# A change to a kernel

A Trainium2 kernel in raw Bass. Each change is traced through the code before it is run; then its result is given, and at the end why.

## The inputs

From the reference program:

~~~python
D_MODEL = 2048
BATCH = 1
SEQ = 256
DEPTH = 1
HEAD_DIM = 128
N_HEADS_TOTAL = D_MODEL // HEAD_DIM
N_HEADS_A = N_HEADS_TOTAL // 2
N_HEADS_B = N_HEADS_TOTAL - N_HEADS_A
DIFF_QK_DIM = HEAD_DIM // 2
WIDTH_A = N_HEADS_A * HEAD_DIM
WIDTH_B = N_HEADS_B * HEAD_DIM
MIX_WIDTH = WIDTH_A + WIDTH_B
IN_PROJ_WIDTH = 3 * WIDTH_A + 3 * WIDTH_B
DILATED_PATTERNS = ((128, 1), (512, 4), (2048, 16))
D_FF = -(-8 * D_MODEL // (3 * 256)) * 256
ROPE_THETA = 10000.0
RMS_EPS = 1e-6
Q_BLOCK = 128
MLSTM_HEADS = 8
MLSTM_QK_DIM = 128
MLSTM_V_DIM = 256
MLSTM_QK_WIDTH = MLSTM_HEADS * MLSTM_QK_DIM
MLSTM_V_WIDTH = MLSTM_HEADS * MLSTM_V_DIM
CHUNK = 64
CONV_WIDTH = D_MODEL
CONV_GROUPS = 16
CONV_K = 3
EPS = 1e-6
SPLIT_WIDTHS = (
    MLSTM_QK_WIDTH, MLSTM_QK_WIDTH,
    MLSTM_V_WIDTH, MLSTM_V_WIDTH, MLSTM_V_WIDTH,
    MLSTM_HEADS, MLSTM_HEADS,
    CONV_WIDTH, CONV_WIDTH, CONV_WIDTH, CONV_WIDTH,
    D_MODEL, D_MODEL,
)
IN_WIDTH = sum(SPLIT_WIDTHS)
def setup_inputs(seed=0):
    out = dict(first_inputs(seed))
    for name, value in second_inputs(seed + 1).items():
        if name != "x":
            out[name + "_2"] = value
    return out
def setup_inputs(seed=0):
    import zlib
    import numpy as np
    out = dict(_drawn_inputs(seed))
    spreads = {}
    factors = {'g_pre_attn': 3.55,
     'g_out_a': 4.558,
     'lambda_q1': 4.378,
     'lambda_k1': 8.0,
     'lambda_q2': 200.0,
     'g_subln_b': 6.363,
     'g_post_attn': 3.449,
     'g_pre_ffn': 2.77,
     'g_post_ffn': 3.972,
     'norm1_w_2': 6.491,
     'b_ada_2': 5.319,
     'headnorm_w_2': 200.0,
     'lambda_k2': 3.005}
    for name, (base, spread) in spreads.items():
        noise = np.random.default_rng([zlib.crc32(name.encode()), seed]).standard_normal(out[name].shape)
        drawn = base * np.exp(spread * noise) if base else spread * noise
        out[name] = __import__('jax').numpy.asarray(drawn.astype(out[name].dtype))
    for name, factor in factors.items():
        out[name] = (out[name] * factor).astype(out[name].dtype)
    return out
~~~

## The kernel

This version passes the check below. Parts that the changes do not touch are left out, as marked.

~~~python
import math
from collections import namedtuple
from contextlib import ExitStack
import numpy as np
import concourse.bass as bass
# ... lines 6 to 11 stand in the diff
AX = mybir.AxisListType
RADD = bass.bass_isa.ReduceOp.add
P = 128
D = 2048
S = 256
NT = S // P
NK = D // P
HD = 128
NH = 8
QKD = 64
MIXW = NH * HD
D_FF = 5632
NKF = D_FF // P
MH = 8
MV = 256
GATES_AT = 8192
CONV_AT = 8208
GAB_AT = 16400
LAMBDA_INIT = 0.8 - 0.6 * math.exp(0.0)
EPS = 1e-6
BIG = 1e30
SQUARES_BOUND = 3.4028235e38 / 256
RAWS = 4
HLS = 4
OUT_BOUND = 1.9e19
ADA_CHUNKS, ADA_OF_C, ADA_FIRST = 144, 96, 32
GATE_AT = (32, 80, 128)
MOD_AT = (48, 96)
TWO_PI_1 = 6.28125
TWO_PI_2 = float(np.float32(np.floor((2 * math.pi - TWO_PI_1) * 2 ** 21) / 2 ** 21))
TWO_PI_3 = float(np.float32(2 * math.pi - TWO_PI_1 - TWO_PI_2))
ROUND = 1.5 * 2 ** 23
Q_K, V_AT, CONV, O_AT, Z_AT, GATE_B, GATE_A, PROJ_B, PROJ_A, OUT_2 = 0, 4, 8, 24, 28, 32, 36, 40, 44, 48
GROUPS_2 = 52
HALVES_2 = 8 * GROUPS_2
EVAC = 11
SWITCHES = {PROJ_B: 0, PROJ_A: 1, OUT_2: 2}
W_IN_COLS = [3072, 4096, 3584, 4608, 5120, 5632, 0, 1024, 512, 1536, 2048, 2560]
QK_GROUPS = [0, 1, 2, 3, 6, 7, 8, 9]
V_GROUPS = [4, 5, 10, 11]
W_OUT_CHUNKS = [(0, 2), (0, 3), (1, 2), (1, 3), (2, 2), (2, 3), (1, 0), (1, 1), (2, 0), (2, 1), (0, 0), (0, 1),
                (3, 0), (3, 1), (3, 2), (3, 3)]
EARLY = 4
DIRECT = (0, 1, 2, 3)
DIRECT_PAIRS = 6
ADA_BEHIND = list(range(20, 64))
ADA_ORDER = [*range(62), *range(64, 78), 62, 63, 78, 79, *range(80, 144)]
ADA_WITH_FFN = 76
UNITS_AT = 40
def first_half(h):
    if h < 8 * EARLY:
        n, g = divmod(h, EARLY)
    else:
        g, n = divmod(h, 8)
    return g, n, n == 0, n == 7
def first_bank(g):
    return 2 * g if g < EARLY else 2 * (g % 2)
def is_direct(h):
    if h >= 8 * EARLY:
        return False
    g, n, *_ = first_half(h)
    return g in DIRECT and n < DIRECT_PAIRS
def qk_turn_bank(i):
    return 3 if i < 3 else 6 if i == 3 else 4
ROPE_AT = [31, 33, 35, 37, 59, 67, 75, 83]
QK_TURN_AT = [(32, 33), (34, 35), (37, 38), (39, 40), (58, 60), (66, 68), (74, 76), (82, 84)]
def qk_turn_at(h, off):
    for i, at in enumerate(QK_TURN_AT):
        if h - off in at:
            return i, at.index(h - off)
    return None
def v_at(h):
    g, r = divmod(h - EVAC, 8)
    return V_GROUPS.index(g) if r == 0 and g in V_GROUPS else None
def unit_at(h, off):
    e, r = divmod(h - UNITS_AT - off, 2)
    return e if r == 0 and 0 <= e < 16 else None
def unit(e):
    return e // 2, 1 - e % 2
def dilated_at(h, off):
# ... lines 92 to 139 left out
class Section:
    def __init__(self, plan, name, body, n_iter, groups=0):
        self.name, self.body, self.n_iter, self.groups = name, body, n_iter, groups
        self.n_chunks = len(body)
        self.n_halves = 2 * sum(kind == "W" for kind, *_ in body)
        self.n_ada = sum(kind == "A" for kind, *_ in body)
# ... lines 146 to 160 left out
        self.before = list(plan.last)
# ... lines 162 to 193 left out
def first_body():
# ... lines 195 to 204 left out
    for c in range(16, 64):
        body.append(("W", c))
        body += [("A",)] * ADA_BEHIND.count(c)
# ... lines 208 to 236 left out
def build(nc, x, c_rows, pos_cols, smalls, lambda_q1, lambda_k1, lambda_q2, lambda_k2,
# ... lines 238 to 240 left out
    ctx = ExitStack()
    with ctx:
        ctx.enter_context(nc.allow_non_contiguous_dma(reason="256 positions as a column"))
        def sb(name, shape, dt=F32):
            return ctx.enter_context(nc.sbuf_tensor(name, shape, dt))
        def sem(name):
            return ctx.enter_context(nc.semaphore(name))
        PS = ctx.enter_context(nc.psum_tensor("PS", [P, 8, 512], F32))
        RAW = sb("RAW", [P, RAWS, 2048])
        HI = sb("HI", [P, HLS, 1024], F32R)
        LO = sb("LO", [P, HLS, 1024], F32R)
        XH = sb("XH", [P, NK, S], F32R)
        XL = sb("XL", [P, NK, S], F32R)
        X = sb("X", [P, NT, D])
        SMALLS = sb("SMALLS", [P, 514])
        COL, BCOL, IDENT, INV = SMALLS[:, 0:146], SMALLS[:, 146:290], SMALLS[:, 290:418], SMALLS[:, 418:514]
        COL2 = COL[:, 96:114]
        MOD = sb("MOD", [P, ADA_CHUNKS])
        SCALE = sb("SCALE", [P, NK])
        MIXC = sb("MIXC", [P, 2])
        ONES = sb("ONES", [P, 1])
        BIAS = sb("BIAS", [P, 2, 1024])
        C_ROW = BIAS[:].rearrange("p a b -> p (a b)")
        SMALL = sb("SMALL", [P, 224])
        WIFH = sb("WIFH", [P, NK, 16], F32R)
        WIFL = sb("WIFL", [P, NK, 16], F32R)
        READ = sb("READ", [P, 8 * EARLY])
        POSI = sb("POSI", [P, NT], I32)
        GATE_ROW = sb("GATE_ROW", [32, P])
        RF = 20880
        R = sb("R", [P, RF])
        max_dram = nc.dram_tensor("max_rows", [MH, S], F32, kind="Internal").ap()
        mod_dram = nc.dram_tensor("mod_rows", [1, len(GATE_AT) * D], F32, kind="Internal").ap()
        POSF, RSTD, SQ, MEANSQ, ROOT = (SMALL[:, n:n + 2] for n in (0, 2, 4, 6, 8))
        LDOT, LEXP, LAM = SMALL[:, 10:12], SMALL[:, 12:14], SMALL[:, 14:15]
        MCOL = SMALL[:, 16:48].rearrange("p (g u h) -> p g u h", g=2, u=NT)
        MSQ, MROOT = SMALL[:, 48:64], SMALL[:, 64:80]
        HSQ, HROOT = SMALL[:, 80:112], SMALL[:, 112:144]
        DEN_A, DEN_B = SMALL[:, 144:145], SMALL[:, 145:146]
        NEG = lambda sc, n=1: SMALL[:, 146 + sc % 8:146 + sc % 8 + n]
        DEN = lambda sc, n=1: SMALL[:, 154 + sc % 8:154 + sc % 8 + n]
        RB0 = lambda e: SMALL[:, 162 + 2 * (e % 4):164 + 2 * (e % 4)]
        RA0 = lambda i: SMALL[:, 16 + 2 * i:18 + 2 * i]
        SQG = SMALL[:, 48:56].rearrange("p (u g) -> p u g", u=NT)
        B_IF = SMALL[0:2 * MH, 176:177]
        GATE_COL = SMALL[:, 184:216]
        def region(at, *shape):
            n = int(np.prod(shape))
            assert at + n <= RF, (at, shape)
            v = R[:, at:at + n]
            if len(shape) == 2:
                return v.rearrange("p (a b) -> p a b", a=shape[0])
            if len(shape) == 3:
                return v.rearrange("p (a b c) -> p a b c", a=shape[0], b=shape[1])
            return v
        XN = region(0, NT, D)
        HT = region(4096, 4, 2 * S)
        JUNK = region(6144, 2048)
        C_ROW_2 = region(13312, 2048)
        ANG = region(16640, NT, 96)
        ANK = region(16832, NT, 96)
        LAMV = region(17120, 4, 64)
        LAMJ = region(17376, 64)
        VO = region(0, NT, 2048)
        XT = region(4096, NK, S)
        JUNKX = region(8192, 2048)
        WHOLE = region(8192, 4, 1024)
        JUNKD = region(8192, 1024)
        QT = [region(at + 1024 * n, 4, S) for at in (8192, 4096) for n in range(4)]
        PART = region(4096, NT, 512)
        MTB = region(8192, NH, S)
        GGA = region(10240, 2048)
        QKY = [region(12288 + 1024 * n, NT, 512) for n in range(2)]
        ROT = region(14336, 2, 512)
        JUNKW = region(14336, 2, 512)
        PX = region(15360, 4, 256)
        PT = region(16384, 8, 384)
        MASKA = region(19456, 384)
        MASKB = region(19840, 384)
        COS = region(20224, NT, 96)
# ... lines 321 to 326 stand in the diff
        YG = region(0, NT, D)
        FT = region(0, NKF, S)
        FG = region(11264, 2, 1024)
        QK2 = region(0, NT, 2048)
        V2 = region(4096, NT, MH * (MV + 1)).rearrange("p u (n e) -> p u n e", e=MV + 1)
        YT = region(8208, NK, S)
        CZ = region(12304, NT, 512)
        UC = region(13328, NT, 512)
        UCT = region(14352, 4, S)
        BG = region(15376, NT, 512)
        MASKM = region(16400, 384)
        MAXB = region(16784, MH, S)
        WX = region(18832, 384)
        PTM = region(19216, 384)
        ROWM = region(19600, S)[0:MH, :]
        QKT = region(19856, 512)
        CONV_Y = region(20368, 2, S)
        ROWB, ROWG, ROWE, ROWF, ROW0, ROW1 = (region(13328 + S * n, S)[0:MH if n != 1 else 2 * MH, :] for n in range(6))
        ROWR = ROWG[0:MH, :]
        WIF = region(15376, NK, 16)
        OT = region(12304, 2, NT, 512)
        GAB = region(12304, NT, 4096)
        HAT = lambda k: QK2[:, k % 4 // 2, 512 * (k // 4) + S * (k % 2):512 * (k // 4) + S * (k % 2) + S]
        GG2 = region(4096, 2048)
        NORMF = region(6144, 2048)
        POST2 = region(0, 2, NT, 512)
        JUNK2 = region(8208, 512)
        SQP = SMALL[:, 170:174].rearrange("p (u n) -> p u n", u=NT)
        SQ2 = SMALL[:, 176:184].rearrange("p (u i) -> p u i", u=NT)
        names = """small_in c_in x_in x_in_1 ms_0 root_0 rstd_0 xn_0 mixc_ready c_silu c_spread cact_ready attn_in pos_in mask_in cs_done angles_done lam_ready
            ada_step gate_ready gate_out c_2_in mod_ready first_rows hi_ready lo_ready half_used group_out
            sq_done ms_ready root_ready rstd_ready rows_normed src_t xt_out pair_t pair_out xh_ready x_ready
            act_chain dve_chain qk_out v_out qk_ready
            qk_t qt_ready s_done neg_ready exp_done t_ready scaled attn_ready r_ready pt_t pt_ready pv_done o_done oc_ready ssq_done
            head_ms head_root mix_rstd mix_ready mix_t mtb_ready part_out wo_sq wo_out y0_ready
            gg_in post_done
            f_silu f_ready f_t xs_hi xs_lo m_in wif_hi wif_lo if_done if_ready f_rows max_out max_in if_t neg_f soft_f
            sum_m en_ready if_cols mq_ready ms_done w_x w_e pm_ready mpv_done mo_done
            zb_silu conv_in conv_t conv_y conv_ready o_sig h_gated mssq m_ms m_root m_rstd z_silu
            ha_ready hat_ready gates_sig merged merge_t mt_ready rows_2 sq_2 x_normf normf_in out_ready last_ready out_done""".split()
        landed = [sem(f"landed{i}") for i in range(RAWS)]
        bias_in = [sem(f"bias_in{i}") for i in range(4)]
        s = namedtuple("Semaphores", names)(*[sem(n) for n in names])
        def wait(eng, which, value):
            if isinstance(value, int) and value <= 0:
                return
            eng.wait_ge(which, value)
        def chain(eng, which):
            count = [0]
            def link(ins):
                count[0] += 1
                ins.then_inc(which, 1)
                eng.wait_ge(which, count[0])
            return link
        FIRST_W = [it for it in secs["first"].items if it["kind"] == "W"]
        BIAS4 = BIAS[:].rearrange("p a b -> p (a b)").rearrange("p (a b) -> p a b", a=4)
        def turned_to(t, n, us):
            if t == 1 and us == (0,):
                return PS[:, 2 + n, 0:256].rearrange("p (k t) -> p k t", t=P)
            return PS[:, 4 + n % 4, :].rearrange("p (k t) -> p k t", t=S)[:, :, positions_of(us)]
        def modulated(n, us):
            return HT[:, n % 4, :].rearrange("p (k t) -> p k t", t=S)[:, :, positions_of(us)]
        def as_it_is(h):
            n, g = divmod(h, EARLY)
            return WHOLE[:, (n * len(DIRECT) + DIRECT.index(g)) % 4, :]
        def bank_of(g):
            return 2 * (g % 2)
        def left(g):
            return secs["second"].group(0, g) + 1
        def stationary(g, n):
            if g == PROJ_A:
                return QK2[:, n % 2, 512 * (n // 2):512 * (n // 2) + 512].rearrange("p (k t) -> p k t", t=S)
            return YT[:, 2 * n:2 * n + 2, :]
        block = ctx.enter_context(nc.Block())
        @block.sync
        def _(sp):
            def load(sec, it, chunk):
                sp.dma_start(RAW[:, it["slot"], :], chunk).then_inc(landed[it["slot"]], 16)
            def ada_dma(sec, it):
                load(sec, it, w_mod[ADA_ORDER[sec.ada_chunk(0, it["ada"])]])
# ... lines 407 to 437 left out
            for it in sec.items:
                g, k = it["what"]
                _, at = source_of(g)
                if k == 0 and g < PROJ_B:
                    if g >= 4:
                        sp.wait_ge(s.group_out, left(g - 4))
                    sp.dma_start(BIAS4[:, g % 4, :], b_in_2[0:1, at:at + 512].to_broadcast([P, 512]))\
# ... lines 445 to 453 left out
        def _(pool):
            def gate_rows(n, rows):
# ... lines 456 to 459 left out
                pool.dma_start(rows, v.to_broadcast([P, D])).then_inc(s.gg_in, 16)
            pool.wait_ge(s.half_used, 26)
            for n, v in enumerate((lambda_q1, lambda_k1, lambda_q2, lambda_k2)):
                pool.dma_start(LAMV[:, n, :], v.to_broadcast([P, QKD])).then_inc(s.attn_in, 16)
# ... lines 464 to 468 left out
            pool.dma_start(C_ROW_2, c_rows[1:2, :].to_broadcast([P, D])).then_inc(s.c_2_in, 16)
# ... lines 470 to 479 left out
            for n in range(MH):
                pool.dma_start(MAXB[:, n, :], max_dram[n:n + 1, :].to_broadcast([P, S])).then_inc(s.max_in, 16)
            pool.wait_ge(s.hat_ready, 4)
            gate_rows(2, GG2)
            pool.dma_start(NORMF, normf_w_2[None, :].to_broadcast([P, D])).then_inc(s.normf_in, 16)
        @block.scalar
        def _(act):
            link = chain(act, s.act_chain)
            def hi_half(sec, i, it, hf):
# ... lines 489 to 497 left out
                act.activation(HI[:, (it["half"] + hf) % HLS, :], whole, ACT.Copy).then_inc(s.hi_ready, 1)
# ... lines 499 to 552 left out
            act.wait_ge(s.dve_chain, 1)
            act.activation(SMALL[:, 175:176], ONES[:, 0:1], ACT.Silu)
            act.wait_ge(s.c_in, 16)
            act.wait_ge(s.dve_chain, 3)
# ... lines 557 to 935 left out
        def _(pe):
            def products(ready, slot, slot_k, bank_of, first, last, rows=range(NT)):
                pe.wait_ge(s.hi_ready, ready)
                for u in rows:
                    xh, xl = (v[:, slot_k, u * P:(u + 1) * P] for v in (XH, XL))
                    for x in (xh, xl):
                        for cc in range(2):
                            pe.matmul(PS[:, bank_of(u, cc), :], x, HI[:, slot, cc * 512:(cc + 1) * 512],
                                      start=first and x is xh, stop=False)
                pe.wait_ge(s.lo_ready, ready)
                for u in rows:
                    for cc in range(2):
                        m = pe.matmul(PS[:, bank_of(u, cc), :], XH[:, slot_k, u * P:(u + 1) * P],
                                      LO[:, slot, cc * 512:(cc + 1) * 512], start=False, stop=last)
                return m
            def narrow_high(sec, h, n, bank, start, us):
                pe.wait_ge(s.hi_ready, sec.half(0, h) + 1)
                for kk in range(2):
                    hi = HI[:, h % HLS, kk * 512:(kk + 1) * 512]
                    for u in us:
                        rows = slice(u * P, (u + 1) * P)
                        pe.matmul(PS[:, bank + u, :], XH[:, 2 * n + kk, rows], hi, start=start and kk == 0, stop=False)
                        pe.matmul(PS[:, bank + u, :], XL[:, 2 * n + kk, rows], hi, start=False, stop=False)
            def narrow_low(sec, h, n, bank, stop, us):
                pe.wait_ge(s.lo_ready, sec.half(0, h) + 1)
                for kk in range(2):
                    lo = LO[:, h % HLS, kk * 512:(kk + 1) * 512]
                    for u in us:
                        m = pe.matmul(PS[:, bank + u, :], XH[:, 2 * n + kk, u * P:(u + 1) * P], lo, start=False,
                                      stop=stop and kk == 1)
                if 1 in us:
                    m.then_inc(s.half_used, 1)
                return m
            def narrow(sec, h, n, bank, start, stop, us=range(NT)):
                narrow_high(sec, h, n, bank, start, us)
                return narrow_low(sec, h, n, bank, stop, us)
            def narrow_direct(sec, h, n, bank, start, stop):
                pe.wait_ge(s.hi_ready, sec.half(0, h) + 1)
                for kk in range(2):
                    for u in range(NT):
                        m = pe.matmul(PS[:, bank + u, :], XT[:, 2 * n + kk, u * P:(u + 1) * P],
                                      as_it_is(h)[:, kk * 512:(kk + 1) * 512], start=start and kk == 0,
                                      stop=stop and kk == 1)
                m.then_inc(s.half_used, 1)
            def down_products():
                sec = secs["down"]
                bank = lambda hf: lambda u, cc: 4 * u + 2 * hf + cc
                for k in range(2):
                    pe.wait_ge(s.xs_lo, k + 1)
                    for hf in range(2):
                        products(sec.half(0, 2 * k + hf) + 1, 2 * k + hf, k, bank(hf), k == 0, False, (1,))
                pe.wait_ge(s.f_ready, 11)
                for k in range(2):
                    for hf in range(2):
                        products(sec.half(0, 2 * k + hf) + 1, 2 * k + hf, k, bank(hf), k == 0, False, (0,)).then_inc(s.half_used, 1)
                for it in sec.items:
                    if it["kind"] != "W" or it["what"][0] < 2:
                        continue
                    k = it["what"][0]
                    pe.wait_ge(s.xs_lo, k + 1)
                    if k == NKF - 2:
                        pe.wait_ge(s.xs_lo, NKF)
                        for u in range(NT):
                            for n in range(4):
                                h = it["half"] + n
                                m = products(sec.half(0, h) + 1, h % HLS, (k + n // 2) % 4, bank(n % 2), False, n >= 2, (u,))
                                if u == 1:
                                    m.then_inc(s.half_used, 1)
                            if u == 0:
                                m.then_inc(s.first_rows, 1)
                        break
                    for hf in range(2):
                        h = it["half"] + hf
                        products(sec.half(0, h) + 1, h % HLS, k % 4, bank(hf), False, False).then_inc(s.half_used, 1)
            def turn(u, k):
                at = (k % 2) * S + u * P
                return pe.transpose(PS[:, k // 2, at:at + P], XN[:, u, k * P:(k + 1) * P], IDENT[:])
            def turn_pair(t, n, us, rows):
                pe.wait_ge(s.rows_normed, rows)
                if n >= 4:
                    pe.wait_ge(s.pair_out, turn_no(t, n - 4, 1))
                for kk in range(2):
                    for i, u in enumerate(us):
                        m = pe.transpose(turned_to(t, n, us)[:, kk, i * P:(i + 1) * P], XN[:, u, (2 * n + kk) * P:(2 * n + kk + 1) * P],
                                         IDENT[:])
                m.then_inc(s.pair_t, 1)
            def keep_busy(bank, count):
                for _ in range(count):
                    pe.transpose(PS[:, bank, 384:512], IDENT[:], IDENT[:])
# ... lines 1025 to 1030 stand in the diff
            for n in range(2):
# ... lines 1032 to 1038 stand in the diff
            for k in range(NK):
                turn(0, k)
            pe.wait_ge(s.rows_normed, 1)
            for k in range(NK):
                m = turn(1, k)
# ... lines 1044 to 1050 stand in the diff
                wait(pe, s.o_done, used[0])
            sec = secs["first"]
            def qk_turn(i, t):
                pe.wait_ge(s.qk_ready, i + 1)
                if i == 0:
                    pe.wait_ge(s.qk_out, 2)
                wait(pe, s.qt_ready, 2 * i + t)
                for kk in range(2):
                    for u in range(NT):
                        cols = slice((2 * t + kk) * P, (2 * t + kk + 1) * P)
                        m = pe.transpose(PS[:, qk_turn_bank(i), kk * S + u * P:kk * S + (u + 1) * P], QKY[i % 2][:, u, cols], IDENT[:])
                m.then_inc(s.qk_t, 1)
            def unit_score(e):
                head, u = unit(e)
                j, rows, nk = head // 2, slice(QKD * (head % 2), QKD * (head % 2) + QKD), P * (u + 1)
                pe.wait_ge(s.qt_ready, 7 + j // 2)
                if e == 0:
                    pe.wait_ge(s.qk_out, 3)
                wait(pe, s.neg_ready, e)
                for m in range(2):
                    ins = pe.matmul(PS[:, 5, m * S:m * S + nk], QT[2 * m][rows, j, u * P:(u + 1) * P], QT[2 * m + 1][rows, j, 0:nk],
                                    start=True, stop=True, skip_group_check=True)
                ins.then_inc(s.s_done, 1)
            def unit_turn(e):
                u = unit(e)[1]
                pe.wait_ge(s.attn_ready, e + 1)
                pe.wait_ge(s.qt_ready, 8)
                wait(pe, s.pt_ready, e)
                for kk in range(u + 1):
                    m = pe.transpose(PS[:, 6, kk * P:(kk + 1) * P], PX[:, 2 * e % 4, kk * P:(kk + 1) * P], IDENT[:])
                m.then_inc(s.pt_t, 1)
            def unit_pv(e):
                head, u = unit(e)
                at = 1024 + head * HD
                pe.wait_ge(s.v_out, 1 + head // 4)
                pe.wait_ge(s.pt_ready, e + 1)
                bank_7_free()
                used[0] += 1
                for kk in range(u + 1):
                    m = pe.matmul(PS[:, 7, 0:HD], PT[:, 6 + e % 2, kk * P:(kk + 1) * P], VO[:, kk, at:at + HD], start=kk == 0,
                                  stop=kk == u)
                m.then_inc(s.pv_done, 1)
            def dilated_score(i):
                pe.wait_ge(s.qt_ready, (12 if i < 4 else 16) - (i % 4 < 2))
                pe.wait_ge(s.neg_ready, 16 + i)
                q, k = QT[4 + i // 4 * 2], QT[5 + i // 4 * 2]
                for u in range(NT):
                    nk = P * (u + 1)
                    m = pe.matmul(PS[:, 5, u * P:u * P + nk], q[:, i % 4, u * P:(u + 1) * P], k[:, i % 4, 0:nk], start=True,
                                  stop=True, skip_group_check=True)
                m.then_inc(s.s_done, 1)
            def dilated_turn(i):
                pe.wait_ge(s.exp_done, 32 + 2 * i + 2)
                pe.wait_ge(s.pt_ready, 16 + i)
                for u in range(NT):
                    for kk in range(u + 1):
                        m = pe.transpose(PS[:, 6, (u + kk) * P:(u + kk + 1) * P], PX[:, 2 * i % 4 + u, kk * P:(kk + 1) * P], IDENT[:])
                m.then_inc(s.pt_t, 1)
            def dilated_pv(i):
                at = i * HD
                pe.wait_ge(s.v_out, 3 + i // 4)
                pe.wait_ge(s.pt_ready, 16 + i + 1)
                bank_7_free()
                used[0] += 1
                for u in range(NT):
                    for kk in range(u + 1):
                        m = pe.matmul(PS[:, 7, u * HD:(u + 1) * HD], PT[:, i, (u + kk) * P:(u + kk + 1) * P], VO[:, kk, at:at + HD],
                                      start=kk == 0, stop=kk == u, skip_group_check=True)
                m.then_inc(s.pv_done, 1)
            def mixb_turn(t):
                pe.wait_ge(s.mix_ready, t + 1)
                pe.wait_ge(s.qt_ready, 16)
                wait(pe, s.mtb_ready, t)
                for kk in range(2):
                    at = 1024 + (2 * t + kk) * HD
                    for u in range(NT):
                        m = pe.transpose(PS[:, 4, kk * S + u * P:kk * S + (u + 1) * P], VO[:, u, at:at + HD], IDENT[:])
                m.then_inc(s.mix_t, 1)
            def mixa_turn(b):
                pe.wait_ge(s.mix_ready, 5 + b)
# ... lines 1131 to 1160 left out
            for h in range(sec.n_halves):
                if h < 96:
                    g, n, start, stop = first_half(h)
                    bank = first_bank(g)
# ... lines 1165 to 1176 left out
                else:
                    g, k = W_OUT_CHUNKS[(h - 96) // 2]
                    n = 2 * k + h % 2
                    bank = 2 if h // 4 in (25, 27, 29) else 0
# ... lines 1181 to 1193 left out
                if h == sec.n_halves - 4:
                    for i in range(4):
                        m = narrow(sec, h + i, n + i, bank, False, i == 3, (0,))
                    m.then_inc(s.first_rows, 1)
                if is_direct(h):
                    narrow_direct(sec, h, n, bank, start, stop)
                else:
                    narrow(sec, h, n, bank, start, stop, (1,) if h >= sec.n_halves - 4 else range(NT))
# ... lines 1202 to 1325 left out
        def _(dve):
            link = chain(dve, s.dve_chain)
            def split_half(sec, i, it, hf):
# ... lines 1329 to 1335 left out
                dve.tensor_tensor(LO[:, slot, :], RAW[:, it["slot"], hf * 1024:(hf + 1) * 1024],
                                  HI[:, slot, :].bitcast(F32), ALU.subtract).then_inc(s.lo_ready, 1)
# ... lines 1338 to 1432 left out
            def to_ffn():
                out_gain(3, 3, 0)
                mean_square(0, SQG[:, 0, :])
                rstd(0, ROOT_OUT[0][0])
                dve.wait_ge(s.wo_out, 4)
                residual_piece(VO, 0, 0)
                residual_piece(VO, 0, 1)
                first_split(secs["ffn"], 0)
                dve.wait_ge(s.sq_done, 4)
                mean_square(0, SQP[:, 0, :])
                rstd(0, ROOT_ROWS[0][0])
                normed_rows((0,), slice(0, 256))
                dve.wait_ge(s.wo_sq, 8)
                mean_square(1, SQG[:, 1, :])
                out_gain(3, 3, 1)
                rstd(1, ROOT_OUT[0][1])
                dve.wait_ge(s.wo_out, 5)
                residual_piece(VO, 1, 0)
                turned_low(0, 0, (0,))
                residual_piece(VO, 1, 1)
                first_split(secs["ffn"], 1)
                dve.wait_ge(s.sq_done, 6)
                mean_square(1, SQP[:, 1, :])
                rstd(1, ROOT_ROWS[0][1])
                normed_rows((1,), slice(0, 256))
                normed_rows(range(NT), slice(256, 512))
                turned_low(0, 0, (1,))
                normed_rows(range(NT), slice(512, 1024))
                turned_low(0, 1, (0, 1))
                first_split(secs["ffn"], 2)
                normed_rows(range(NT), slice(1024, 2048))
                first_split(secs["ffn"], 3)
                turned_low(0, 2, (0, 1))
            def to_second():
                def out_part(u, n):
                    cols = slice(1024 * n, 1024 * n + 1024)
                    dve.tensor_tensor(YG[:, u, cols], PS[:, 4 * u + 2 * n:4 * u + 2 * n + 2, :].rearrange("p c n -> p (c n)"),
                                      GG[:, cols], ALU.mult).then_inc(s.wo_out, 1)
                dve.wait_ge(s.gg_in, 32)
                dve.wait_ge(s.first_rows, 2)
                out_part(0, 0)
                dve.wait_ge(s.sq_done, 7)
                out_part(0, 1)
                dve.wait_ge(s.sq_done, 8)
                mean_square(0, SQP[:, 0, :])
                rstd(0, ROOT_OUT[1][0])
                dve.wait_ge(s.wo_out, 7)
                residual_piece(YG, 0, 0)
                residual_piece(YG, 0, 1)
                second_squares(0, 6)
                dve.wait_ge(s.sq_done, 9)
                mean_square(0, SQP[:, 0, :])
                rstd(0, ROOT_ROWS[1][0])
                normed_rows((0,), slice(0, 512))
                dve.wait_ge(s.sq_done, 10)
                out_part(1, 1)
                dve.wait_ge(s.sq_done, 11)
                mean_square(1, SQP[:, 1, :])
                out_part(1, 0)
                turned_low(1, 0, (0,))
                rstd(1, ROOT_OUT[1][1])
                dve.wait_ge(s.wo_out, 9)
                residual_piece(YG, 1, 0)
                turned_low(1, 1, (0,))
                residual_piece(YG, 1, 1)
                first_split(secs["second"], 0)
                dve.wait_ge(s.sq_done, 13)
                mean_square(1, SQP[:, 1, :])
                rstd(1, ROOT_ROWS[1][1])
                normed_rows((1,), slice(0, 512))
                first_split(secs["second"], 1)
                normed_rows(range(NT), slice(512, 1024))
                turned_low(1, 0, (1,))
                turned_low(1, 1, (1,))
                normed_rows(range(NT), slice(1024, 2048))
                turned_low(1, 2, (0, 1))
                first_split(secs["second"], 2)
                turned_low(1, 3, (0, 1))
                first_split(secs["second"], 3)
            link(dve.memset(ONES[:], 1.0))
# ... lines 1513 to 1518 stand in the diff
                dve.wait_ge(s.small_in, 16)
                dve.tensor_copy(MIXC[:, 0:1], COL2[:, 16:17])
                dve.tensor_scalar(MIXC[:, 1:2], COL2[:, 17:18], 1.0 - LAMBDA_INIT, None, ALU.mult).then_inc(s.mixc_ready, 1)
            def first_rstd_0():
                dve.wait_ge(s.sq_done, 1)
                dve.tensor_scalar(MEANSQ[:, 0:1], SQ[:, 0:1], 1.0 / D, EPS, ALU.mult, ALU.add).then_inc(s.ms_0, 1)
                dve.wait_ge(s.root_0, 1)
                dve.reciprocal(RSTD[:, 0:1], ROOT[:, 0:1]).then_inc(s.rstd_0, 1)
                dve.wait_ge(s.rstd_0, 1)
                dve.tensor_scalar(XN[:, 0, :], X[:, 0, :], RSTD[:, 0:1], None, ALU.mult).then_inc(s.xn_0, 1)
            def first_rstd_1():
                dve.wait_ge(s.sq_done, 2)
                dve.tensor_scalar(MEANSQ[:, 1:2], SQ[:, 1:2], 1.0 / D, EPS, ALU.mult, ALU.add).then_inc(s.ms_ready, 1)
                dve.wait_ge(s.root_ready, 1)
                dve.reciprocal(RSTD[:, 1:2], ROOT[:, 1:2]).then_inc(s.rstd_ready, 1)
            def angles():
                dve.wait_ge(s.pos_in, 16)
                link(dve.tensor_copy(POSF, POSI[:]))
                for u in range(NT):
                    link(dve.tensor_scalar(ANG[:, u, :], INV, POSF[:, u:u + 1], None, ALU.mult))
            def wrapped(quarter, dst):
                link(dve.tensor_scalar(ANK, ANG, 1.0 / (2 * math.pi), quarter, ALU.mult, ALU.add))
                link(dve.tensor_scalar(ANK, ANK, ROUND, None, ALU.add))
                link(dve.tensor_scalar(ANK, ANK, -ROUND, None, ALU.add))
                link(dve.scalar_tensor_tensor(out=dst, in0=ANK, scalar=-TWO_PI_1, in1=ANG, op0=ALU.mult, op1=ALU.add))
                for part in (TWO_PI_2, TWO_PI_3):
                    link(dve.scalar_tensor_tensor(out=dst, in0=ANK, scalar=-part, in1=dst, op0=ALU.mult, op1=ALU.add))
                if quarter:
                    link(dve.tensor_scalar(dst, dst, math.pi / 2, None, ALU.add))
                clamped = dve.tensor_scalar(dst, dst, 3.1415925, -3.1415925, ALU.min, ALU.max)
                if quarter:
                    clamped.then_inc(s.angles_done, 1)
                else:
                    link(clamped)
            def lambdas():
                dve.wait_ge(s.attn_in, 64)
                link(dve.tensor_tensor_reduce(LAMJ, LAMV[:, 0, :], LAMV[:, 1, :], 1.0, 0.0, ALU.mult, ALU.add, LDOT[:, 0:1]))
                dve.tensor_tensor_reduce(LAMJ, LAMV[:, 2, :], LAMV[:, 3, :], 1.0, 0.0, ALU.mult, ALU.add, LDOT[:, 1:2])\
                   .then_inc(s.lam_ready, 1)
            def factor():
                dve.wait_ge(s.cs_done, 3)
                link(dve.tensor_tensor(LAM, LEXP[:, 0:1], LEXP[:, 1:2], ALU.subtract))
                link(dve.tensor_scalar(LAM, LAM, LAMBDA_INIT, -1.0, ALU.add, ALU.mult))
            def first_scale(n):
                v = MOD[:, 4 * n:4 * n + 4]
                dve.wait_ge(s.ada_step, 4 * n + 4)
                link(dve.tensor_tensor(v, v, BCOL[:, 4 * n:4 * n + 4], ALU.add))
                dve.scalar_tensor_tensor(out=SCALE[:, 2 * n:2 * n + 2], in0=MOD[:, 4 * n + 1:4 * n + 4:2], scalar=1.0,
                                         in1=COL[:, 2 * n:2 * n + 2], op0=ALU.add, op1=ALU.mult).then_inc(s.mod_ready, 1)
            def x_low(n):
                pair = slice(2 * n, 2 * n + 2)
                dve.wait_ge(s.xh_ready, n + 1)
                dve.tensor_tensor(XL[:, pair, :], XT[:, pair, :], XH[:, pair, :].bitcast(F32), ALU.subtract).then_inc(s.x_ready, 1)
            def mixb_low(t):
                pair = slice(8 + 2 * t, 10 + 2 * t)
                dve.wait_ge(s.xh_ready, 8 + t + 1)
                dve.tensor_tensor(XL[:, pair, :], MTB[:, 2 * t:2 * t + 2, :], XH[:, pair, :].bitcast(F32), ALU.subtract)\
                   .then_inc(s.x_ready, 1)
            def mixa_low(b):
                dve.wait_ge(s.xh_ready, 13 + b)
                quad = slice(4 * b, 4 * b + 4)
                dve.scalar_tensor_tensor(out=XL[:, quad, :].rearrange("p k t -> p (k t)"),
                                         in0=PS[:, 4:6, :].rearrange("p b n -> p (b n)"), scalar=MIXC[:, 0:1],
                                         in1=XH[:, quad, :].rearrange("p k t -> p (k t)").bitcast(F32), op0=ALU.mult,
                                         op1=ALU.subtract).then_inc(s.x_ready, 1)
            def rope(i):
                g = QK_GROUPS[i]
                if i == 0:
                    dve.wait_ge(s.cs_done, 2)
                half, tab = (QKD // 2, 64) if i < 4 else (HD // 2, 0)
                heads = 256 // half
                dve.wait_ge(s.half_used, 29 + g if g < EARLY else 8 * g + 8)
                if i >= 2:
                    dve.wait_ge(s.qk_t, 2 * i - 2)
                wait(dve, s.qk_ready, i)
                def halves(v):
                    v = v.rearrange("p u (h e) -> p u h e", e=2 * half)
                    return v[:, :, :, 0:half], v[:, :, :, half:2 * half]
                p1, p2 = halves(PS[:, first_bank(g):first_bank(g) + 2, :])
                y1, y2 = halves(QKY[i % 2])
                t1, t2 = (ROT[:, n, :].rearrange("p (u h e) -> p u h e", u=NT, e=half) for n in range(2))
                co = COS[:, :, tab:tab + half].unsqueeze(2).to_broadcast([P, NT, heads, half])
                si = SIN[:, :, tab:tab + half].unsqueeze(2).to_broadcast([P, NT, heads, half])
# ... lines 1602 to 1667 left out
            def out_gain(n, g, u=0):
                cols = slice(512 * g, 512 * g + 512)
                gain = GGA[:, cols].unsqueeze(1).to_broadcast([P, NT, 512])
                bank = 2 if g == 1 else 0
                if g == 3:
                    dve.wait_ge(s.wo_sq, 2 * n + 1 + u)
                    dve.tensor_tensor(VO[:, u, cols], PS[:, bank + u, :], GGA[:, cols], ALU.mult).then_inc(s.wo_out, 1)
# ... lines 1675 to 1678 left out
                else:
                    dve.tensor_tensor(VO[:, :, cols], PS[:, bank:bank + 2, :], gain, ALU.mult).then_inc(s.wo_out, 1)
# ... lines 1681 to 1895 left out
            def leave(g):
                y = PS[:, bank_of(g):bank_of(g) + 2, :]
                dve.wait_ge(s.half_used, sec.half(0, 8 * g + 8))
                if g >= OUT_2:
# ... lines 1900 to 1902 left out
                    dve.tensor_tensor(POST2[:, i % 2], y, GG2[:, cols].unsqueeze(1).to_broadcast([P, NT, 512]), ALU.mult)\
# ... lines 1904 to 1922 left out
                bias = BIAS4[:, g % 4:g % 4 + 1, :].to_broadcast([P, NT, 512])
# ... lines 1924 to 1949 left out
            def scale_rows(i):
# ... lines 1951 to 1953 left out
                dve.tensor_tensor(v, v, NORMF[:, 512 * i:512 * i + 512].unsqueeze(1).to_broadcast([P, NT, 512]), ALU.mult)\
# ... lines 1955 to 2051 left out
def laid_out(inputs):
# ... lines 2053 to 2061 left out
    def first():
        for n in range(16):
            yield [np.concatenate([rows(w["w_in"][:, W_IN_COLS[g]:W_IN_COLS[g] + 512], 2 * k, 2)
                                   for g, k, *_ in (first_half(2 * n), first_half(2 * n + 1))], axis=1)]
        for n in range(16, 48):
            g, k, _, _ = first_half(2 * n)
# ... lines 2068 to 2094 left out
def constants():
# ... lines 2096 to 2098 left out
    count = causal * ((q - k <= 128) * 1 + ((q - k) % 4 == 0) + ((q - k) % 16 == 0))
    mask_a = np.where(count > 0, -np.log(np.maximum(count, 1)), BIG)
# ... lines 2101 to 2119 left out
~~~

## The check

Each version is built for the chip and then run in the instruction-level simulator with its race detector on. The run must end, and the outputs must be finite and agree with the reference within bounds. A version can fail by a data race, a semaphore race, a deadlock, NaN or inf, wrong values, a read of memory that it has not written, or a refusal by the build. The simulator fills memory that was never written with NaN and refuses most reads of bytes that still belong to an earlier tile.

## Change 1, to the kernel above

~~~diff
--- before.py
+++ after.py
@@ -6,6 +6,7 @@
 from concourse import mybir
 F32 = mybir.dt.float32
 F32R = mybir.dt.float32r
+BF16 = mybir.dt.bfloat16
 I32 = mybir.dt.int32
 ALU = mybir.AluOpType
 ACT = mybir.ActivationFunctionType
@@ -321,6 +322,7 @@
         SIN = region(20416, NT, 96)
         OCB = region(20608, 2, HD)
         ONES_SQUARE = region(20608, P)
+        ONES_BF16 = region(20352, 256).bitcast(BF16)
         C_IN = region(13312, 2048)[0:1, :]
         OCA = [region(14336 + 256 * n, NT, HD) for n in range(4)]
         GG = region(17024, 2048)
@@ -1025,6 +1027,27 @@
             def run_warm(bank, count):
                 for _ in range(count):
                     pe.matmul(PS[:, bank, 0:P], ONES_SQUARE, ONES_SQUARE, start=True, stop=True)
+            def warm(m, n, count, a, b, bank=7):
+                for _ in range(count):
+                    pe.matmul(PS[0:m, bank, 0:n], a, b, start=True, stop=True)
+            def first_warm():
+                v = HI[:, 3, :]
+                x = v[:, 0:P]
+                warm(P, 512, 4, x, v[:, 0:512])
+                warm(P, 512, 4, x, v[:, 0:1].to_broadcast([P, 512]))
+                warm(64, 512, 4, v[:, 0:64], v[:, 0:512])
+                warm(P, 256, 4, x, v[:, 0:256])
+                warm(P, 512, 4, ONES_BF16[:, 0:P], ONES_BF16[:, 0:512])
+                warm(P, 128, 4, x, v[:, 0:128])
+            def second_warm():
+                v = HI[:, 3, :]
+                x = v[:, 0:P]
+                warm(P, 512, 4, x, v[:, 8:520], 0)
+                warm(P, 512, 4, x, v[:, 0:512].rearrange("p (a b) -> p b a", a=2), 0)
+                warm(P, 512, 4, x, v.rearrange("p (n a) -> p n a", a=2)[:, :, 0], 0)
+                warm(P, 512, 4, x, v[:, 0:512].rearrange("p (a b c) -> p b a c", a=2, c=4), 0)
+                warm(P, 512, 4, x, v[:, 0:512].rearrange("p (a b c) -> p b a c", a=2, c=16), 0)
+                warm(P, 512, 4, x, v[:, 0:512], 0)
             pe.wait_ge(s.dve_chain, 2)
             run_warm(7, 9)
             pe.wait_ge(s.c_silu, 1)
@@ -1032,7 +1055,8 @@
                 for b in (2 * n, 2 * n + 1):
                     m = pe.matmul(PS[:, b, :], ONES_SQUARE, C_ROW[:, 512 * b:512 * b + 512], start=True, stop=True)
                 m.then_inc(s.c_spread, 1)
-            run_warm(7, 22)
+            pe.wait_ge(s.dve_chain, 6)
+            first_warm()
             pe.wait_ge(s.small_in, 16)
             pe.wait_ge(s.cact_ready, 1)
             pe.wait_ge(s.xn_0, 1)
@@ -1044,7 +1068,7 @@
                 if k % 4 == 3:
                     m.then_inc(s.src_t, 1)
             pe.wait_ge(s.xt_out, 1)
-            run_warm(0, 14)
+            second_warm()
             pe.wait_ge(s.xt_out, 4)
             used = [0]
             def bank_7_free():
@@ -1513,6 +1537,8 @@
             link(dve.memset(ONES_SQUARE, 1.0))
             link(dve.memset(C_ROW, 0.0))
             link(dve.memset(GATE_COL, 0.0))
+            link(dve.memset(HI[:, 3, :].bitcast(F32), 1.0))
+            link(dve.memset(ONES_BF16, 1.0))
             dve.wait_ge(s.cact_ready, 1)
             sec = secs["first"]
             def first_columns():
~~~

### Trace

1. The hunks, in order.
 - A `BF16` name is added.
 - `ONES_BF16 = region(20352, 256).bitcast(BF16)` is a new view of `R`, floats 20352 to 20607.
 - `warm`, `first_warm` and `second_warm` are new PE helpers. They read `HI[:, 3, :]` and `ONES_BF16`, and write PSUM bank 7 or bank 0.
 - `run_warm(7, 22)` becomes `pe.wait_ge(s.dve_chain, 6)` and `first_warm()`.
 - `run_warm(0, 14)` becomes `second_warm()`, after `xt_out >= 1`.
 - DVE gains two linked memsets, on `HI[:, 3, :].bitcast(F32)` and on `ONES_BF16`.

2. Does `dve_chain` reach 6 exactly when the new buffers are written? Each `link` adds one and waits for it. The order is `ONES` 1, `ONES_SQUARE` 2, `C_ROW` 3, `GATE_COL` 4, `HI` slot 3 at 5, `ONES_BF16` 6. PE's wait for 6 therefore covers both writers, and the earlier waits (PE for 2, ACT for 1 and 3) name memsets in front of the insertion. Any absolute `dve_chain` wait above 4 on another engine would be shifted by two. None is printed, though much ACT code is left out. Later `link` calls use their own count and stay consistent.

3. Can the new wait hang? DVE reaches 6 before its `dve.wait_ge(s.cact_ready, 1)`, and the memsets wait only on their own chain. PE gives `c_spread` before the new wait, so ACT's route to `cact_ready` is not held behind it. No cycle appears.

4. Shapes and sizes. `HI[:, 3, :]` is [128, 1024] F32R.
 - `v[:, 8:520]` has 512 columns and ends inside 1024.
 - The step-2 view takes 512 of 1024.
 - `a=2` over 512 gives 256 x 2; `a=2, c=4` gives 64 x 2 x 4; `a=2, c=16` gives 16 x 2 x 16. All hold 512 elements.
 - Each output is at most 512 fp32, which is 2048 bytes and one bank. The Trainium skill's PSUM page limits one matmul output to one bank, and this fits.
 - The 64-column stationary writes `PS[0:64, 7, 0:512]`, starting at partition 0.
 - 256 floats recast as bf16 give 512 elements, so `ONES_BF16[:, 0:512]` is in range, as 20608 is below 20880.
 - Some moving operands have three or four dimensions against a two-dimensional output. The element counts agree; no printed line shows a builder demand for equal rank.

5. Operand types. Both operands of each matmul share a dtype, F32R with F32R or BF16 with BF16, and the output is fp32 PSUM. `HI` slot 3 is written through an F32 view and read as F32R. Does the build demand that a float32r operand be produced by a write in that type? The Trainium skill does not say, and no printed line settles it. The value 1.0 is finite, so the simulator sees no NaN. This stays open as a residual build risk.

6. `ONES_BF16` shares bytes with other views. `COS` spans 20224 to 20415 and `SIN` 20416 to 20607, so it covers the last 64 floats of `COS` and all of `SIN`. Can the angle work overwrite them while PE still reads? `angles()` starts with `dve.wait_ge(s.pos_in, 16)`. The position load lies in omitted lines; the Pool queue's small loads follow `pool.wait_ge(s.half_used, 26)`, which PE can meet only after `first_warm`. The first use of the tables is `rope(0)`, at half 31 by `ROPE_AT`. If the load is in that Pool group, the order is transitive: PE reads, `half_used`, Pool, `pos_in`, DVE. In the other direction, the tables are written in full after the ones, so no stale ones are read. `CONV_Y`, at 20368, belongs to the second block. Early views such as `XN`, `XT`, `WHOLE` and `C_IN` end below 20224, and `ONES_SQUARE` starts at 20608.

7. `HI` slot 3 and the weight halves. Could ACT write half 3 into slot 3 during the warm matmuls? `is_direct(h)` holds for h below 24: h = 4n+g, with n at most 5 and g in 0..3. `narrow_direct` reads `WHOLE`, not `HI`. The first non-direct halves are 24 to 27, and slot 3 is half 27, as 27 % 4 = 3. The producer lines for direct halves are omitted, but four `WHOLE` slots serve 24 direct halves, so reuse for half 23 needs half 19 consumed. PE consumes half 19 after `second_warm`, so half 27's write comes behind those reads through `half_used`. The DVE memset is ordered in front of the same reads by `dve_chain`, which orders the two writers as well. The later data replaces all 1024 columns.

8. Bank 7 under `first_warm`. The `c_spread` products use banks 0 to 3 only (n = 0: 0 and 1; n = 1: 2 and 3). Nothing printed reads bank 7 before the turns. `turn(0, 14)` and `turn(0, 15)` then overwrite 256 columns of it, and `turn(1, 14)` and `turn(1, 15)` the rest. All are PE writes, and the PSUM page states that matmuls complete in program order. The old warm-up already used bank 7 at this point; the new one widens from 128 to 512 columns. Each has `start=True`, so nothing accumulates.

9. Bank 0 under `second_warm`. The second round of turns raises `src_t` at k = 3, 7, 11, 15. The first group, k = 0 to 3, fills banks 0 and 1 whole, both row blocks included. `pe.wait_ge(s.xt_out, 1)` guards the rewrite. Does the wider write touch unread columns? Bank 0 holds only k = 0 and 1, for u = 0 and 1: columns 0 to 511. If `xt_out` 1 marks the first four-chunk evacuation, the whole bank is free; the evacuation itself is omitted. Readers of other groups are on banks 2 to 7, and the skill's collision rule is per bank and quadrant, so they stay clear. The following group's first product opens bank 0 with `start=kk == 0`, clearing the bits, so the junk sums do not reach a result.

10. DVE's neighbours. `HI` slot 3 and `ONES_BF16` are new bytes for the early DVE stream, and the removed warm calls carried no wait. `xn_0` comes somewhat later but nothing depends on time. `dve.wait_ge(s.cact_ready, 1)` still follows the memsets.

11. Weighing. No certain fault appears: the writers come before the readers by `dve_chain` 6, and the junk never enters a sum. The riskiest new access is the read of `HI` slot 3 as F32R, closed for ordering by `pe.wait_ge(s.dve_chain, 6)` and, on reuse, by `half_used`. The remaining risks are a build refusal over the F32-written float32r operand or its multi-dimensional views, and less likely a race over the overlapped tables through omitted lines. The forecast is a pass, with refusal by the build as the chief alternative.

Verdict before the run: it passes the check (chance of passing: 64 in 100).

### Result

The version passed the check. It also gave the right result on a Trainium2 chip.

## Why change 1 passed

A near version was refused by the build:

~~~text
AssertionError: memset: ap has dtype dt.float32r, which MEMSET cannot write (the compiler back end fails NEFF generation with NCC_IXCG864, an ISA check); memset a float32 bitcast of the access pattern instead, ap.bitcast(dt.float32), which fills it with the constant's float32 bits (a float32r matmul truncates the low 12 mantissa bits of whatever the tile holds)
  line 2143, in kernel: build(nc, **args)
  line 1349, in build: @block.vector
  line 1540, in _: link(dve.memset(HI[:, 3, :], 1.0))
~~~

From that version to this one:

~~~diff
--- before.py
+++ after.py
@@ -1028,7 +1028,7 @@
                 for _ in range(count):
                     pe.matmul(PS[:, bank, 0:P], ONES_SQUARE, ONES_SQUARE, start=True, stop=True)
-            def warm(m, n, count, a, b):
+            def warm(m, n, count, a, b, bank=7):
                 for _ in range(count):
-                    pe.matmul(PS[0:m, 7, 0:n], a, b, start=True, stop=True)
+                    pe.matmul(PS[0:m, bank, 0:n], a, b, start=True, stop=True)
             def first_warm():
                 v = HI[:, 3, :]
@@ -1043,10 +1043,10 @@
                 v = HI[:, 3, :]
                 x = v[:, 0:P]
-                warm(P, 512, 4, x, v[:, 8:520])
-                warm(P, 512, 4, x, v[:, 0:512].rearrange("p (a b) -> p b a", a=2))
-                warm(P, 512, 4, x, v.rearrange("p (n a) -> p n a", a=2)[:, :, 0])
-                warm(P, 512, 4, x, v[:, 0:512].rearrange("p (a b c) -> p b a c", a=2, c=4))
-                warm(P, 512, 4, x, v[:, 0:512].rearrange("p (a b c) -> p b a c", a=2, c=16))
-                warm(P, 512, 4, x, v[:, 0:512])
+                warm(P, 512, 4, x, v[:, 8:520], 0)
+                warm(P, 512, 4, x, v[:, 0:512].rearrange("p (a b) -> p b a", a=2), 0)
+                warm(P, 512, 4, x, v.rearrange("p (n a) -> p n a", a=2)[:, :, 0], 0)
+                warm(P, 512, 4, x, v[:, 0:512].rearrange("p (a b c) -> p b a c", a=2, c=4), 0)
+                warm(P, 512, 4, x, v[:, 0:512].rearrange("p (a b c) -> p b a c", a=2, c=16), 0)
+                warm(P, 512, 4, x, v[:, 0:512], 0)
             pe.wait_ge(s.dve_chain, 2)
             run_warm(7, 9)
@@ -1538,5 +1538,5 @@
             link(dve.memset(C_ROW, 0.0))
             link(dve.memset(GATE_COL, 0.0))
-            link(dve.memset(HI[:, 3, :], 1.0))
+            link(dve.memset(HI[:, 3, :].bitcast(F32), 1.0))
             link(dve.memset(ONES_BF16, 1.0))
             dve.wait_ge(s.cact_ready, 1)
~~~

It holds because the new PE reads are on bytes already written, in a form the instruction can write. The easiest break was `HI`, declared `F32R`: the memset names `HI[:, 3, :].bitcast(F32)`.

The near version differs there in `memset(HI[:, 3, :], 1.0)`. The message says MEMSET cannot write float32r and prescribes the float32 bitcast. The rule comes from the message. It also says a float32r matmul truncates the low 12 mantissa bits, which costs nothing for 1.0. The near run stopped at this line, so it shows nothing later.

Order: the memsets make `dve_chain` 5 and 6, and PE waits for 6 before `first_warm()`. `second_warm()` writes bank 0 only after `xt_out` 1. Bank 0 holds chunks 0 and 1, and `src_t` first rises at k = 3; that `xt_out` 1 empties the bank rests on left-out lines. Its junk meets no sum: the next printed product there is half 0 in `narrow_direct`, with `start=start and kk == 0`, where `first_half(0)` makes `start` true; by the PSUM page that clears the bits and overwrites. Bank 7 is overwritten by the transposes for k = 14 and 15.

The trace in hindsight. The forecast was right. Step 2 decided the ordering by recounting `dve_chain` to 6, and steps 8 and 9 the banks. One quotation is wrong: step 9 gives `start=kk == 0`, which is the flag of the bank 7 products, while bank 0 is opened by `start=start and kk == 0` with `start` true, so its conclusion stands.

Step 5 met the deciding line but asked only whether a reader would refuse the float32-written operand. It missed that MEMSET cannot write float32r, so the bitcast is what the build requires. Step 11's chief alternative feared that same form.

The result settles that this operand, the multi-dimensional moving views and the bf16 memset are accepted, and that no race was reported on this schedule. The position load in step 6, the producers of `WHOLE` and `HI` in step 7 and the evacuation in step 9 rested on left-out lines.

To carry over. When a change adds a memset on a float32r buffer, check the dtype of the access pattern it writes: here the build accepts the float32 bitcast and refuses float32r itself.
